# A change to a kernel

A Trainium2 kernel in raw Bass. Each change is traced through the code before it is run; then its result is given, and at the end why.

## The inputs

From the reference program:

~~~python
D_MODEL = 1024
BATCH = 1
SEQ = 512
DEPTH = 2
CHUNK = 64
N_META = 16
N_MIXERS = 2
D_FF = 4 * D_MODEL
EPS = 1e-6
M_HEADS = 8
M_DQK = D_MODEL // (2 * M_HEADS)
M_DV = D_MODEL // M_HEADS
M_QK = M_HEADS * M_DQK
M_V = M_HEADS * M_DV
M_IN = 2 * M_QK + 2 * M_V + 2 * M_HEADS
M_CHUNK = 64
A_HEADS = 8
A_DH = D_MODEL // (2 * A_HEADS)
A_DV = 2 * A_DH
Q_BLOCK = 128
SUBLN_EPS = 1e-5
N_MLSTM = (DEPTH + 1) // 2
N_DIFF = DEPTH // 2
kernel_name = "hybrid_mlstm_diffattn_stream_encoder"
_drawn_inputs = setup_inputs
def setup_inputs(seed: int = 0) -> dict:
    key = jax.random.key(seed)
    ks = jax.random.split(key, 16)
    nrm = jax.random.normal
    f32 = jnp.float32
    x = nrm(ks[0], (BATCH, SEQ, D_MODEL), f32)
    meta_tokens = nrm(ks[1], (N_META, D_MODEL), f32)
    norm_gains = 1.0 + 0.02 * nrm(ks[2], (DEPTH, 2, D_MODEL), f32)
    mlstm_w_in = nrm(ks[3], (N_MLSTM, D_MODEL, M_IN), f32) * D_MODEL ** -0.5
    ig_bias = 0.1 * nrm(ks[4], (N_MLSTM, M_HEADS), f32)
    fg_bias = jnp.linspace(3.0, 6.0, M_HEADS, dtype=f32)[None, :] + 0.1 * nrm(ks[5], (N_MLSTM, M_HEADS), f32)
    mlstm_b_gate = jnp.concatenate([ig_bias, fg_bias], axis=-1)
    mlstm_head_gain = 1.0 + 0.02 * nrm(ks[6], (N_MLSTM, M_V), f32)
    mlstm_w_out = nrm(ks[7], (N_MLSTM, M_V, D_MODEL), f32) * M_V ** -0.5
    diff_w_in = nrm(ks[8], (N_DIFF, D_MODEL, 3 * D_MODEL), f32) * D_MODEL ** -0.5
    diff_lambda = 0.1 * nrm(ks[9], (N_DIFF, 4, A_DH), f32)
    diff_head_gain = 1.0 + 0.02 * nrm(ks[10], (N_DIFF, A_HEADS * A_DV), f32)
    diff_w_out = nrm(ks[11], (N_DIFF, A_HEADS * A_DV, D_MODEL), f32) * (A_HEADS * A_DV) ** -0.5
    mlp_w_up = nrm(ks[12], (DEPTH, D_MODEL, D_FF), f32) * D_MODEL ** -0.5
    mlp_w_down = nrm(ks[13], (DEPTH, D_FF, D_MODEL), f32) * D_FF ** -0.5
    final_gain = 1.0 + 0.02 * nrm(ks[14], (D_MODEL,), f32)
    return {"x": x, "meta_tokens": meta_tokens, "norm_gains": norm_gains,
            "mlstm_w_in": mlstm_w_in, "mlstm_b_gate": mlstm_b_gate,
            "mlstm_head_gain": mlstm_head_gain, "mlstm_w_out": mlstm_w_out,
            "diff_w_in": diff_w_in, "diff_lambda": diff_lambda,
            "diff_head_gain": diff_head_gain, "diff_w_out": diff_w_out,
            "mlp_w_up": mlp_w_up, "mlp_w_down": mlp_w_down, "final_gain": final_gain}
def setup_inputs(seed=0):
    import zlib
    import numpy as np
    out = dict(_drawn_inputs(seed))
    spreads = {}
    factors = {'mlstm_head_gain': 5.08, 'diff_lambda': 8.0, 'diff_head_gain': 7.245, 'final_gain': 2.853}
    for name, (base, spread) in spreads.items():
        noise = np.random.default_rng([zlib.crc32(name.encode()), seed]).standard_normal(out[name].shape)
        drawn = base * np.exp(spread * noise) if base else spread * noise
        out[name] = __import__('jax').numpy.asarray(drawn.astype(out[name].dtype))
    for name, factor in factors.items():
        out[name] = (out[name] * factor).astype(out[name].dtype)
    return out
~~~

## The kernel

This version passes the check below. Parts that the changes do not touch are left out, as marked.

~~~python
from contextlib import ExitStack
import math
import concourse.bass as bass
from concourse import mybir
ALU = mybir.AluOpType
ACT = mybir.ActivationFunctionType
AX = mybir.AxisListType
F32 = mybir.dt.float32
F32R = mybir.dt.float32r
BF16 = mybir.dt.bfloat16
ds = bass.ds
P = 128
# ... lines 13 to 19 left out
GROUPS = FF // D
# ... lines 21 to 38 left out
PAIRS = 8 * GROUPS
def is_up(i):
    return 0 <= i < PAIRS and i % 8 < 4
def crossed(i):
    return is_up(i) and i >= PLAIN
PRODUCTS = ("A11", "A12", "S2", "S3", "S1", "S4", "A22")
def pe_order():
    for i in range(PAIRS):
# ... lines 47 to 49 left out
DONE = counted(pe_order())
READY = counted((i, e) for i in range(PAIRS) for e in (("A1", "S23", "S14", "A22") if crossed(i) else (0, 1)))
PLAINS = counted((i, m) for i in range(PAIRS) if not crossed(i) for m in range(2))
RANK = counted(i for i in range(PAIRS) if crossed(i))
N_DONE, N_READY, N_PLAIN, N_CROSSED = (len(x) for x in (DONE, READY, PLAINS, RANK))
SUMS = {"C11": 1, "U2": 2, "U3": 3, "C22": 4, "U4": 5, "C12": 6, "C21": 7}
FREED = {"A12": "C11", "S2": "U2", "S3": "U3", "S1": "U4", "S4": "C12", "A22": "C21"}
SLOT = {"A11": 0, "A12": 1, "S2": 2, "S3": 3, "S1": 4, "S4": 5, "A22": 6}
FORM = {"S1": 0, "S2": 1, "S3": 2, "A22": 3}
# ... lines 59 to 98 left out
def program(nc, a, out):
    with ExitStack() as ctx:
# ... lines 101 to 119 left out
        al = new("al", [P, CB, T], F32R)
        a_end = cursor[0]
        ring_at = cursor[0]
        wh = new("wh", [P, RING, CB, P], F32R)
        wl = new("wl", [P, RING, CB, P], F32R)
        raw = new("raw", [P, RAW, CB, 2 * P])
        tbuf = new("tbuf", [P, T])
        abuf_at = cursor[0]
        abuf = new("abuf", [P, T])
        acc = new("acc", [P, T])
        rb = new("rb", [P, T])
        ident = new("ident", [P, P])
        ones_r = new("ones_r", [P, P], F32R)
        ones = ones_r[:, :].bitcast(F32)
        head_mean = new("head_mean", [P, P], F32R)
        gains = new("gains", [P, 56])
        eps_d = new("eps_d", [P, 1])
        eps_s = new("eps_s", [P, 1])
        bias_i = new("bias_i", [HEADS, 1])
        bias_f = new("bias_f", [64, 1])
        stat = new("stat", [P, 2, 8])
        lam = new("lam", [P, 8])
        ucol = new("ucol", [P, 5, HEADS])
        arena = cursor[0]
        w0 = [arena]
        xin = place("xin", [P, 4, D], F32, w0, limit)
        meta_in = place("meta_in", [NMETA, D], F32, w0, limit)
        gain_rows = place("gain_rows", [32, P], F32, w0, limit)
        more_rows = place("more_rows", [24, P], F32, w0, limit)
        w0 = [arena]
        qkf, vf0, nf = (place(n, [P, T], F32, w0, limit) for n in ("qkf", "vf0", "nf"))
        sqh, sql = (place(n, [P, T], F32R, w0, limit) for n in ("sqh", "sql"))
        dmat = place("dmat", [P, DW], F32, w0, limit)
        phi, plo = (place(n, [P, DW], F32R, w0, limit) for n in ("phi", "plo"))
        dsum_at = w0[0]
        dsum = place("dsum", [P, T], F32, w0, limit)
        dsl = place("dsl", [P, T], F32R, [dsum_at], limit)
        dsh = place("dsh", [P, T], F32R, w0, limit)
        ks, qhs, qls, vh, vl, of, mbc, nmbc = (
            [place(f"{name}{par}", shape, dt, w0, limit) for par in range(2)]
            for name, shape, dt in (("ks", [P, T], F32R), ("qhs", [P, T], F32R), ("qls", [P, T], F32R),
                                    ("vh", [P, 5, P], F32R), ("vl", [P, 5, P], F32R), ("of", [P, T], F32), ("mbc", [P, T], F32),
                                    ("nmbc", [P, T], F32)))
        w0 = [arena]
        th = place("th", [P, 4, 4, HALF], F32R, w0, limit)
        t_at = w0[0]
        tl = place("tl", [P, 4, 4, HALF], F32R, w0, limit)
        tf = place("tf", [P, 4, 4, HALF], F32, [t_at], limit)
        r0, half_at = [ring_at], w0[0]
        hi, lo, lof = [], [], []
        for half, at in ((0, r0), (1, w0)):
            hi.append(place(f"hi{half}", [P, 28, P], F32R, at, limit))
            lo_at = at[0]
            lo.append(place(f"lo{half}", [P, 28, P], F32R, at, limit))
            lof.append(place(f"lof{half}", [P, 28, P], F32, [lo_at], limit))
        u2, u3, u4 = (place(n, [P, HALF], F32, r0, ring_at + 2 * RING * CB * P * 4) for n in ("u2", "u3", "u4"))
        tb = [tbuf, place("tbuf1", [P, T], F32, w0, limit)]
        ab = [abuf, place("abuf1", [P, T], F32, w0, limit)]
        t1 = place("t1", [P, HALF], F32, w0, limit)
        yn = [place(f"yn{q}", [P, 2, T], F32, [at + 8 * P * 4], at + 20 * P * 4)
              for q, at in enumerate((ring_at, ring_at + 28 * P * 4, half_at, half_at + 28 * P * 4))]
        w0 = [a_at]
        gx, gabs, gexp, gln, glf, gone = (place(n, [64, T], F32, w0, a_end)
                                          for n in ("gx", "gabs", "gexp", "gln", "glf", "gone"))
        gi, gb, gu, gm, gnm = (place(n, [HEADS, T], F32, w0, a_end) for n in ("gi", "gb", "gu", "gm", "gnm"))
        graw = place("graw", [P, CB, 16], F32, w0, a_end)
        gwh = place("gwh", [P, CB, 40], F32R, w0, a_end)
        gwl = place("gwl", [P, CB, 40], F32R, w0, a_end)
        lamv = place("lamv", [P, 4, DQK], F32, [arena], limit)
        w0 = [arena]
        vf1 = place("vf1", [P, T], F32, w0, limit)
        qf1 = vf1
        kf1 = place("kf1", [P, T], F32, w0, limit)
        s3 = [ring_at + 3 * CB * P * 4], [ring_at + (RING + 3) * CB * P * 4]
        qm = [[place(f"qm0{c}", [P, X], F32R, s3[0], limit) for c in range(2)],
              [place(f"qm1{c}", [P, X], F32R, w0, limit) for c in range(2)]]
        qst = [[place(f"qst0{c}", [P, X], F32R, s3[1], limit) for c in range(2)],
               [place(f"qst1{c}", [P, X], F32R, w0, limit) for c in range(2)]]
        z6 = [a_at + 6 * T * 4], [a_at + (CB + 6) * T * 4]
        khm = [[place(f"khm0{c}", [P, T], F32R, z6[0], a_end) for c in range(2)],
               [place(f"khm1{c}", [P, T], F32R, w0, limit) for c in range(2)]]
        klh = [[place(f"klh0{c}", [P, T], F32R, z6[1], a_end) for c in range(2)],
               [place(f"klh1{c}", [P, T], F32R, w0, limit) for c in range(2)]]
        vth1 = [place(f"vth1{par}", [P, 4, P], F32R, w0, limit) for par in range(2)]
        vtl1 = [place(f"vtl1{par}", [P, 4, P], F32R, w0, limit) for par in range(2)]
        vmeta = [place(f"vmeta{par}", [96, P], F32R, w0, limit) for par in range(2)]
        att_at = w0[0]
        ath = place("ath", [P, 4, X], F32R, w0, limit)
        atl = place("atl", [P, 4, X], F32R, w0, limit)
        att_meta = place("att_meta", [96, X], F32R, w0, limit)
        w0_mask = [att_at]
        qmask = place("qmask", [P, X], F32, w0_mask, limit)
        kmask = place("kmask", [P, T], F32, w0_mask, limit)
        attn = place("attn", [P, 4, T], F32, w0, limit)
        es = [[place("e00", [P, T], F32, w0, limit), place("e01", [P, T], F32, w0, limit)],
              [tbuf, place("e11", [P, T], F32, w0, limit)]]
        zf = place("zf", [P, X], F32, w0, limit)
        sqh1 = place("sqh1", [P, X], F32R, w0, limit)
        sql1 = place("sql1", [P, X], F32R, [abuf_at + 4 * NMETA], limit)
        hg = place("hg", [P, CB, X], F32, [y_at], y_end)
        fin = place("fin", [P, 4, D], F32, [arena], limit)
        ps = ctx.enter_context(nc.psum_tensor("ps", [P, 8, 512], F32))
        gate_rows = nc.dram_tensor("gate_rows", [2 * HEADS, T], F32).ap()
        def sem(name):
            return ctx.enter_context(nc.semaphore(name))
        def sems(names):
            return [sem(n) for n in names.split()]
        raw_in = [sem(f"raw_in{i}") for i in range(RAW)]
        mrow_in = [sem(f"mrow_in{i}") for i in range(2)]
        nrow_in = [sem(f"nrow_in{i}") for i in range(2)]
        small_in, gains_in, more_in, meta_come, lamv_in, m_sent, nm_sent, out_sent = sems("small_in gains_in more_in meta_come lamv_in m_sent nm_sent out_sent")
        ones_made, consts, ident_made, gain_t, gain_rd, gw_zero, gwh_done, gw_ready = sems(
            "ones_made consts ident_made gain_t gain_rd gw_zero gwh_done gw_ready")
        x_t, hx_rd, meta_t0, hm_rd = sems("x_t hx_rd meta_t0 hm_rd")
        split_hi, split_lo, unit_done, evac = sems("split_hi split_lo unit_done evac")
        h_ready, yh_done, y_ready, sq_done, acc_done, sum_done, ln_done, rb_ready = sems(
            "h_ready yh_done y_ready sq_done acc_done sum_done ln_done rb_ready")
        sqa_done, ah_done, a_ready = sems("sqa_done ah_done a_ready")
        m_raw = [sem(f"m_raw{i}") for i in range(RAW)]
        m_hi, m_lo, s_made, m_done, c_done, m_relu, m_evac = sems("m_hi m_lo s_made m_done c_done m_relu m_evac")
        yn_done, t_made, th_done, tl_done, y2_hi, y2_lo, t1_done = sems("yn_done t_made th_done tl_done y2_hi y2_lo t1_done")
        gate_mm, gate_dve, gate_act, u_t, ucol_rd = sems("gate_mm gate_dve gate_act u_t ucol_rd")
        sq_hi, sq_lo, sq_hi1, sq_lo1 = sems("sq_hi sq_lo sq_hi1 sq_lo1")
        p_done, ph_done, vh_done, vl_done = sems("p_done ph_done vh_done vl_done")
        stack_hi, stack_lo, v_t, dexp, dready, emn_done = sems(
            "stack_hi stack_lo v_t dexp dready emn_done")
        s_done, p_ready, pv_done, den_done, num_rd, den_sq, x_rd, ssq_done, t_rd = sems(
            "s_done p_ready pv_done den_done num_rd den_sq x_rd ssq_done t_rd")
        dsum_first, dsum_done, dsh_done, dsl_done = sems("dsum_first dsum_done dsh_done dsl_done")
        lsig, w_done, hln_done, e_done, rs_rd, z_mul, zh_rd, z_ready = sems(
            "lsig w_done hln_done e_done rs_rd z_mul zh_rd z_ready")
        x_in = [sem(f"x_in{i}") for i in range(4)]
        unit_in = [sem(f"unit_in{i}") for i in range(3)]
        half_in = sem("half_in")
        qhi_done, qlo_done, khi_done, klo_done, v_t1, vt_rd1, meta_t, meta_rd = sems(
            "qhi_done qlo_done khi_done klo_done v_t1 vt_rd1 meta_t meta_rd")
        pv_done1, pv_rd1, ssq_done1, hln_done1, rs_rd1, z_mul1, zh_rd1 = sems(
            "pv_done1 pv_rd1 ssq_done1 hln_done1 rs_rd1 z_mul1 zh_rd1")
        sc_done = [sem(f"sc_done{c}") for c in range(2)]
        max_done = [sem(f"max_done{c}") for c in range(2)]
        exp_done = [sem(f"exp_done{c}") for c in range(2)]
        rden_rd, e1_rd, attn_rd, at_t, at_rd, atl_rd = sems("rden_rd e1_rd attn_rd at_t at_rd atl_rd")
        mask_base, mask_half, mask_made, qm_done, vtl_rd1, metal_rd, vm_rd1, vm_dup, meta_dup = sems(
            "mask_base mask_half mask_made qm_done vtl_rd1 metal_rd vm_rd1 vm_dup meta_dup")
        lam_dve, lam_act = sems("lam_dve lam_act")
        hg_done, fsum, fln, frs, fmul_act, fmul_dve = sems("hg_done fsum fln frs fmul_act fmul_dve")
        out_t = [sem(f"out_t{i}") for i in range(2)]
        w_in0, w_in1 = a["mlstm_w_in"][0], a["diff_w_in"][0]
        w_out0, w_out1 = a["mlstm_w_out"][0], a["diff_w_out"][0]
        def columns(w, c0, n):
            return w.rearrange("(k p) m -> p k m", p=P)[:, :, ds(c0, n)]
        def halves(t):
            return t.rearrange("p (s n) -> p s n", s=2)
        def banks(u, spans):
            b = 2 * (u % 2)
            return ps[:, b:b + 2, 0:HALF] if len(spans) == 2 else ps[:, u % 4, 0:X]
        def tokens(t, spans):
            return halves(t) if len(spans) == 2 else t[:, NMETA:T]
        def mlp_shape(layer):
            return (0, HALF) if layer == 0 else (NMETA, X // 2)
        def slots(i, m):
            return slice(20 * m, 20 * m + CB)
        def plain_bank(layer, i, m):
            k = 2 * (i % 8) + m
            if is_up(i):
                return UP_BANKS[layer][k]
            k -= 8
            if layer == 0:
                return 4 + 2 * m
            return LAST_BANKS[k] if i >= PAIRS - 4 else 4 + k % 4
        def plain_out(layer, i, m):
            b = plain_bank(layer, i, m)
            return ps[:, b:b + 2, 0:HALF] if layer == 0 else ps[:, b, 0:X]
        def last_use(i, item):
            p = i - 2
            if crossed(p):
                return DONE[p, item]
            return DONE[p, 1 if item in ("S4", "A22") else 0]
        def last_plain_use(i, m):
            p = i - 2
            if crossed(p):
                return DONE[p, "A22" if m else "A12"]
            return DONE[p, m]
        block = ctx.enter_context(nc.Block())
        @block.sync
        def _(sp):
# ... lines 306 to 343 left out
                for j in range(2):
                    load(j, columns(w, 512 + 256 * j, 256), base + 4 + 2 * j - 2)
            def mlp(layer):
                up = a["mlp_w_up"][layer]
                down = a["mlp_w_down"][layer].rearrange("(g k p) m -> g p k m", k=CB, p=P)
                for i in range(PAIRS):
                    g, j = i // 8, i % 4
                    if i < 2:
                        sp.wait_ge(split_lo, (U_OUT0, U_OUT1)[layer] + (6, 8)[i])
                    else:
                        sp.wait_ge(m_lo, layer * N_READY + READY[i - 2, "A22" if crossed(i - 2) else 1])
                    src = columns(up, g * D + 256 * j, 256) if is_up(i) else down[g, :, :, 256 * j:256 * j + 256]
                    sp.dma_start(raw[:, i % 2, :, :], src).then_inc(m_raw[i % 2], 16)
            head0(0, None)
            with sp.Fori(1, HEADS) as i:
                head0(i, i * 3 - 2)
            out_weights(w_out0, U_OUT0)
            mlp(0)
            for j in range(3):
                sp.wait_ge(m_lo, READY[PAIRS - 2 + j // 2, 1])
                sp.dma_start(raw[:, j // 2, :, P * (j % 2):P * (j % 2) + P], columns(w_in1, D * j, P)).then_inc(unit_in[j], 16)
            with sp.Fori(1, HEADS) as i:
                for j in range(3):
                    load_unit(j, columns(w_in1, i * P + D * j, P), i * 3 + (U_IN1 + j - 2))
            out_weights(w_out1, U_OUT1)
            mlp(1)
            for i in range(4):
                sp.wait_ge(fmul_act, i + 1)
                sp.wait_ge(fmul_dve, i + 1)
                sp.dma_start(out[0, P * i:P * (i + 1), :], fin[:, i, :]).then_inc(out_sent, 16)
            sp.wait_ge(out_sent, 4 * 16)
        @block.gpsimd
        def _(pool):
            nc.gpsimd.memset(ones, 1.0).then_inc(ones_made, 1)
            pool.wait_ge(ones_made, 1)
            nc.gpsimd.affine_select(out=ident[:, :], in_=ones, compare_op=ALU.is_equal, fill=0.0, base=0,
                                    pattern=[[-1, P]], channel_multiplier=1).then_inc(ident_made, 1)
            nc.gpsimd.memset(gwh[:, :, :].bitcast(F32), 0.0).then_inc(gw_zero, 1)
            nc.gpsimd.memset(gwl[:, :, :].bitcast(F32), 0.0).then_inc(gw_zero, 1)
            nc.gpsimd.memset(eps_d[:, :], EPS).then_inc(consts, 1)
            nc.gpsimd.memset(eps_s[:, :], SUBLN_EPS).then_inc(consts, 1)
            nc.gpsimd.memset(head_mean[:, :].bitcast(F32), 1.0 / P).then_inc(consts, 1)
            pool.wait_ge(consts, 3)
            for par in range(2):
                nc.gpsimd.memset(qls[par][64:128, :].bitcast(F32), 0.0).then_inc(consts, 1)
            pool.wait_ge(consts, 5)
            for c in range(1, CB):
                pool.wait_ge(sq_done, c + 1)
                wait(pool, acc_done, c if c > 1 else 0)
                nc.gpsimd.tensor_tensor(acc[:, :], abuf[:, :] if c == 1 else acc[:, :], (abuf, tbuf)[c % 2][:, :],
                                        ALU.add).then_inc(acc_done, 2 if c == 1 else 1)
            nc.gpsimd.memset(gone[:, :], 1.0).then_inc(consts, 1)
            pool.wait_ge(consts, 6)
            pool.wait_ge(gate_dve, 8)
            pool.dma_start(gate_rows[0:HEADS, :], gm[:, :]).then_inc(m_sent, 16)
            pool.wait_ge(gate_dve, 10)
            pool.dma_start(gate_rows[HEADS:2 * HEADS, :], gnm[:, :]).then_inc(nm_sent, 16)
            pool.wait_ge(m_sent, 16)
            def m_row(n, p):
                pool.dma_start(mbc[p][:, :], gate_rows[ds(n, 1), :].broadcast_to([P, T])).then_inc(mrow_in[p], 16)
            def nm_row(n, p):
                pool.dma_start(nmbc[p][:, :], gate_rows[ds(n + HEADS, 1), :].broadcast_to([P, T])).then_inc(nrow_in[p], 16)
            def step0(hd, par, pair):
                n1, n2 = hd + 1, hd + 2
                if exists(n2):
                    wait(pool, dexp, n1)
                    m_row(n2, par)
                if exists(n1):
                    pool.wait_ge(dexp, n1 + 1)
                    for c0, w in DIAG:
                        blk = dmat[0:w, c0:c0 + w]
                        last = nc.gpsimd.affine_select(out=blk, in_=blk, compare_op=ALU.is_ge, fill=0.0, base=0,
                                                       pattern=[[1, w]], channel_multiplier=-1)
                    last.then_inc(dready, 1)
                if exists(n2):
                    if isinstance(hd, int) and n2 == 0:
                        pool.wait_ge(nm_sent, 16)
                    wait(pool, x_rd, n1)
                    nm_row(n2, par)
            for hd in range(-2, HEADS):
# ... lines 424 to 430 stand in the diff
                nc.gpsimd.memset(vmeta[par][:, :].bitcast(F32), 0.0).then_inc(mask_made, 1)
            pool.wait_ge(mask_base, 1)
            nc.gpsimd.affine_select(out=qmask[0:64, :], in_=qmask[0:64, :], compare_op=ALU.is_ge, fill=0.0, base=0,
                                    pattern=[[1, X]], channel_multiplier=-P)
            nc.gpsimd.affine_select(out=kmask[0:64, :], in_=kmask[0:64, :], compare_op=ALU.is_ge, fill=0.0,
                                    base=-NMETA - 64, pattern=[[1, T]], channel_multiplier=-P).then_inc(mask_base, 1)
            pool.wait_ge(mask_base, 2)
            nc.gpsimd.affine_select(out=qmask[0:64, :], in_=qmask[0:64, :], compare_op=ALU.is_ge, fill=0.0, base=63,
                                    pattern=[[-1, X]], channel_multiplier=P)
            nc.gpsimd.affine_select(out=kmask[0:64, :], in_=kmask[0:64, :], compare_op=ALU.is_ge, fill=0.0,
# ... lines 441 to 446 stand in the diff
                    nc.gpsimd.tensor_copy(khm[par][c][b1:b1 + 64, :], kmask[b1:b1 + 64, :]).then_inc(mask_made, 1)
            pool.wait_ge(mask_made, 10)
            nc.gpsimd.memset(att_meta[:, :].bitcast(F32), 0.0).then_inc(mask_made, 1)
            with pool.Fori(0, HEADS) as i:
                pool.wait_ge(sq_hi1, i + 1)
                nc.gpsimd.tensor_tensor(sql1[:, :], abuf[:, NMETA:T], sqh1[:, :].bitcast(F32),
                                        ALU.subtract).then_inc(sq_lo1, 1)
        @block.scalar
        def _(act):
            def copy(o, i, scale=1.0):
                return nc.scalar.activation(o, i, ACT.Copy, scale=scale)
            def split(u, k, layer):
                if k % 2 == 0:
                    o = u - (U_OUT0, U_OUT1)[layer]
                    act.wait_ge(raw_in[k // 2], 32 * layer + 16 + 16 * (o == 6) if k == 2 else 16 * layer + 16)
                wait(act, unit_done, u - RING + 1)
                copy(wh[:, k, :, :], raw[:, k // 2, :, P * (k % 2):P * (k % 2) + P]).then_inc(split_hi, 1)
            def split_unit(u, j, layer, head):
                act.wait_ge(unit_in[j], head * 16 + (CAME[layer][j] + 1) * 16)
                if layer == 0 and j == 0:
                    act.wait_ge(half_in, head * 16 + 16)
                wait(act, unit_done, u - 2)
                copy(wh[:, j, :, :], raw[:, j // 2, :, P * (j % 2):P * (j % 2) + P]).then_inc(split_hi, 1)
            def norm_prep(n, b, spans):
                t0 = spans[0][0]
                copy(yh[:, b, t0:T], h[:, b, t0:T], gains[:, 8 * n + b:8 * n + b + 1]).then_inc(yh_done, 1)
                wait(act, acc_done, 8 * n + b if n > 0 else b - 1)
                sq = tbuf if n == 0 and b % 2 else abuf
                nc.scalar.activation(sq[:, t0:T], h[:, b, t0:T], ACT.Square).then_inc(sq_done, 1)
            def norm_factor(n, spans, bank=B_SUM):
                act.wait_ge(sum_done, n + 1)
                src = ps[:, bank:bank + 2, 0:HALF] if len(spans) == 2 else ps[:, bank, 0:X]
                nc.scalar.activation(tokens(rb[:, :], spans), src, ACT.Ln, bias=eps_d[:, 0:1], scale=1.0 / D).then_inc(ln_done, 1)
                act.wait_ge(ln_done, n + 1)
                nc.scalar.activation(tokens(rb[:, :], spans), tokens(rb[:, :], spans), ACT.Exp, scale=-0.5).then_inc(rb_ready, 1)
            nc.scalar.preload_act_table_set("natural_log_exp_and_others")
            act.dma_start(gain_rows[:, :], a["norm_gains"].rearrange("l n (c p) -> (l n c) p", p=P)).then_inc(gains_in, 16)
            act.dma_start(meta_in[:, :], a["meta_tokens"]).then_inc(meta_come, 16)
            for n, (name, first) in enumerate((("mlstm_head_gain", "l"), ("diff_head_gain", "l"), ("final_gain", ""))):
                src = a[name].rearrange("l (c p) -> (l c) p" if first else "(c p) -> c p", p=P)
                act.dma_start(more_rows[8 * n:8 * n + 8, :], src).then_inc(more_in, 16)
            act.wait_ge(meta_t0, 1)
            copy(h[:, :, 0:NMETA], ps[:, 7, 0:P].rearrange("p (c t) -> p c t", t=NMETA)).then_inc(hm_rd, 1)
            act.wait_ge(hm_rd, 1)
            act.wait_ge(gain_rd, 1)
            for c in range(CB):
                act.wait_ge(hx_rd, c + 1)
                norm_prep(0, c, ALL)
                if c in (0, 2):
                    split_unit(c // 2, c // 2, 0, 0)
            split_unit(2, 2, 0, 0)
            norm_factor(0, ALL, 4)
            fg = slice(FG_ROW, FG_ROW + HEADS)
            act.wait_ge(gate_dve, 2)
            nc.scalar.activation(gabs[fg, :], gx[fg, :], ACT.Abs).then_inc(gate_act, 1)
            act.wait_ge(gate_act, 1)
            nc.scalar.activation(gexp[fg, :], gabs[fg, :], ACT.Exp, scale=-1.0).then_inc(gate_act, 1)
            act.wait_ge(gate_act, 2)
            nc.scalar.activation(gln[fg, :], gexp[fg, :], ACT.Ln, bias=1.0).then_inc(gate_act, 1)
            def decays(n1, par, pair):
                wait(act, dsum_done, n1)
                act.wait_ge(mrow_in[1 - par], pair * 16 + 16 * (par + 1))
                for n, (j, t0, t1, _, _) in enumerate(PIECES):
                    rows = TILES0[j][1]
                    last = nc.scalar.activation(dmat[0:rows, DCOL[n]:DCOL[n + 1]], mbc[1 - par][0:rows, t0:t1], ACT.Exp,
                                                bias=ucol[0:rows, j, ds(n1, 1)], scale=-1.0)
                last.then_inc(dexp, 1)
            def row(par, pair):
                act.wait_ge(nrow_in[1 - par], pair * 16 + 16 * (par + 1))
                nc.scalar.activation(nmbc[1 - par][:, :], nmbc[1 - par][:, :], ACT.Exp, scale=2.0).then_inc(emn_done, 1)
            def step0(hd, par, pair):
                n1, nxt = hd + 1, exists(hd + 1)
                first = isinstance(hd, int) and hd < 0
                if exists(hd):
                    wait(act, pv_done, hd)
                    for n, (c0, c1) in enumerate(P_CUTS):
                        act.wait_ge(p_done, hd * len(P_CUTS) + (n + 1))
                        rows = 16 if c0 == D_FULL else P
                        copy(phi[0:rows, c0:c1], dmat[0:rows, c0:c1]).then_inc(ph_done, 1)
                if nxt and not first:
# ... lines 527 to 593 left out
            def plain_hi(layer, i, m):
                act.wait_ge(m_raw[i % 2], 16 * (PAIRS // 2 * layer + i // 2 + 1))
                if i >= 2:
                    act.wait_ge(m_done, layer * N_DONE + last_plain_use(i, m))
# ... lines 598 to 610 left out
            def mlp(layer, spans):
                t0, w = mlp_shape(layer)
                mid = t0 + w
                items, ranks, norm = layer * N_DONE, layer * N_CROSSED, 2 * layer + 1
                def form_hi(i, group):
                    act.wait_ge(s_made, 4 * (ranks + RANK[i] - 1) + (3 if group == "S23" else 4))
                    act.wait_ge(m_done, items + last_use(i, "S3" if group == "S23" else "S4"))
                    rows = slice(8, 16) if group == "S23" else slice(16, 24)
                    copy(hi[1 - i % 2][:, rows, :], lof[1 - i % 2][:, rows, :]).then_inc(m_hi, 1)
                def natural_hi(i, both):
                    act.wait_ge(m_raw[i % 2], 16 * (PAIRS // 2 * layer + i // 2 + 1))
                    act.wait_ge(m_done, items + last_use(i, "A12" if both else "A22"))
# ... lines 623 to 626 left out
                def snap(i):
                    act.wait_ge(m_done, items + DONE[i, "A11"])
# ... lines 629 to 653 left out
                def finish(i, m):
                    if is_up(i):
                        squares(i, m)
                    elif i >= PAIRS - 4:
                        last_down(i, m)
                def scaled_hi(q):
                    act.wait_ge(yn_done, 8 * layer + 8)
                    act.wait_ge(m_done, items + DONE[3, 1])
# ... lines 662 to 666 left out
                for i in range(PAIRS):
# ... lines 668 to 683 left out
                    elif 1 <= i < PAIRS - 1:
                        plain_hi(layer, i + 1, 1)
                    if not crossed(i):
                        if layer == 0 and i == PAIRS - 1:
                            act.wait_ge(m_done, DONE[i, 0])
# ... lines 689 to 696 left out
                    if i + 2 < PAIRS:
# ... lines 698 to 701 left out
                    elif layer == 0 and i == PAIRS - 1:
# ... lines 703 to 706 left out
                finish(PAIRS - 1, 1)
# ... lines 708 to 711 left out
            act.wait_ge(m_done, N_DONE)
# ... lines 713 to 821 left out
        def _(dve):
# ... lines 823 to 1006 left out
            def mlp(layer, spans):
                t0, w = mlp_shape(layer)
                mid = t0 + w
                items, ranks, norm = layer * N_DONE, layer * N_CROSSED, 2 * layer + 1
                gain = lambda kb: gains[:, 8 * norm + kb:8 * norm + kb + 1]
                def form(i, name, after):
# ... lines 1013 to 1018 left out
                    if name == "S1":
                        if i in (8, 9):
                            dve.wait_ge(y2_lo, 4 * layer + 4)
                        dve.wait_ge(m_raw[i % 2], 16 * (PAIRS // 2 * layer + i // 2 + 1))
                    wait(dve, s_made, after and made + after)
                    dve.wait_ge(m_done, items + last_use(i, name))
# ... lines 1025 to 1031 left out
                def natural_lo(i, both):
                    dve.wait_ge(m_hi, layer * N_READY + READY[i, "A1" if both else "A22"])
# ... lines 1034 to 1038 left out
                def total(i, name):
# ... lines 1040 to 1042 left out
                    if name == "C11":
                        dve.wait_ge(m_done, items + DONE[i, "A12"])
# ... lines 1045 to 1047 left out
                    elif name == "U2":
                        dve.wait_ge(m_done, items + DONE[i, "S2"])
                        wait(dve, c_done, base)
                        o, x, y = u2[:, 0:w], t1[:, 0:w], p("S2")
                    elif name == "U3":
                        dve.wait_ge(m_done, items + DONE[i, "S3"])
                        dve.wait_ge(c_done, base + SUMS["U2"])
                        o, x, y = u3[:, 0:w], u2[:, 0:w], p("S3")
                    elif name == "C22":
                        dve.wait_ge(m_done, items + DONE[i, "S1"])
# ... lines 1058 to 1062 left out
                    elif name == "C12":
                        dve.wait_ge(m_done, items + DONE[i, "S4"])
                        dve.wait_ge(c_done, base + SUMS["U4"])
                        o, x, y = tb[0][:, second], u4[:, 0:w], p("S4")
                    else:
                        dve.wait_ge(m_done, items + DONE[i, "A22"])
                        dve.wait_ge(c_done, base + SUMS["U3"])
                        o, x, y = tb[1][:, first], u3[:, 0:w], p("A22")
# ... lines 1071 to 1075 left out
                def evacuate(i, m):
                    dve.wait_ge(m_done, items + DONE[i, m])
# ... lines 1078 to 1087 left out
                    if i >= PAIRS - 4:
# ... lines 1089 to 1126 left out
                for i in range(PAIRS):
# ... lines 1128 to 1148 left out
                    elif 1 <= i < PAIRS - 1:
# ... lines 1150 to 1152 left out
                    if layer == 0 and i == PAIRS - 1:
# ... lines 1154 to 1172 left out
                    elif i + 2 < PAIRS:
                        plain_lo(layer, i + 2, 0)
                    elif layer == 0 and i == PAIRS - 1:
# ... lines 1176 to 1187 left out
                evacuate(PAIRS - 1, 1)
# ... lines 1189 to 1318 left out
        def _(pe):
# ... lines 1320 to 1483 left out
            def mlp(layer, spans):
                t0, w = mlp_shape(layer)
                mid = t0 + w
                items, ranks, norm = layer * N_DONE, layer * N_CROSSED, 2 * layer + 1
                ready, plains = layer * N_READY, layer * N_PLAIN
                u_out = (U_OUT0, U_OUT1)[layer]
                def plain(i, m):
# ... lines 1491 to 1498 left out
                    if crossed(i - 1) and m == 0:
                        pe.wait_ge(c_done, 7 * ranks + summed(i - 1, "U3" if layer == 1 and i == PAIRS - 4 else "U2"))
                    if layer == 1 and i in (PAIRS - 4, PAIRS - 3):
                        pe.wait_ge(c_done, 7 * ranks + summed(PAIRS - 5, (("U3", "U4"), ("C12", "C21"))[i - PAIRS + 4][m]))
# ... lines 1503 to 1513 left out
                    last.then_inc(m_done, 1)
                def product(i, name):
                    n = 7 * (i % 8) + PRODUCTS.index(name)
                    bank = n % 8
                    if name in ("A11", "S2", "S1", "A22"):
                        group = {"A11": "A1", "S2": "S23", "S1": "S14", "A22": "A22"}[name]
# ... lines 1520 to 1545 left out
                    last.then_inc(m_done, 1)
                for i, item in pe_order():
                    if item in (0, 1):
# ... lines 1549 to 1551 left out
                        k = 2 * (i - PAIRS + 4) + item
# ... lines 1553 to 1732 left out
~~~

## The check

Each version is built for the chip and then run in the instruction-level simulator with its race detector on. The run must end, and the outputs must be finite and agree with the reference within bounds. A version can fail by a data race, a semaphore race, a deadlock, NaN or inf, wrong values, a read of memory that it has not written, or a refusal by the build. The simulator fills memory that was never written with NaN and refuses most reads of bytes that still belong to an earlier tile.

## Change 1, to the kernel above

~~~diff
--- before.py
+++ after.py
@@ -424,7 +424,7 @@
                 step0(hd, hd % 2, hd // 2)
             pool.wait_ge(z_ready, HEADS)
             pool.dma_start(lamv[:, :, :], a["diff_lambda"][0:1].broadcast_to([P, 4, DQK])).then_inc(lamv_in, 16)
-            pool.wait_ge(m_done, N_DONE)
+            pool.wait_ge(m_done, DONE[PAIRS - 5, "A22"])
             nc.gpsimd.memset(qmask[0:64, :], NEG)
             nc.gpsimd.memset(kmask[0:64, :], 1.0).then_inc(mask_base, 1)
             for par in range(2):
@@ -441,6 +441,8 @@
                                     base=NMETA + P - 1, pattern=[[-1, T]], channel_multiplier=P).then_inc(mask_base, 1)
             pool.wait_ge(mask_half, 1)
             for par in (1, 0):
+                if par == 0:
+                    pool.wait_ge(m_done, N_DONE)
                 for c in range(2):
                     b1 = 64 - 64 * c
                     nc.gpsimd.tensor_copy(qm[par][c][b1:b1 + 64, :], qmask[b1:b1 + 64, :]).then_inc(mask_made, 1)
~~~

### Trace

1. Hunk 1 lowers the pool wait ahead of the `qmask` and `kmask` memsets from `m_done >= N_DONE` to `DONE[PAIRS - 5, "A22"]`. The `vmeta` memsets and the affine_selects follow it. Hunk 2 adds `pool.wait_ge(m_done, N_DONE)` before the `par == 0` copies into `qm`/`khm`. The `par == 1` copies then run on the early wait plus `mask_base` and `mask_half`. No shape, bank or increment changes.

2. Does the key exist? `GROUPS` = 4096/1024 = 4, so `PAIRS` = 32 and `PAIRS - 5` = 27. 27 % 8 = 3 makes it an up pair. The tensor queue waits on `summed(PAIRS - 5, ... "C12", "C21")`, names that only crossed pairs have, so `(27, "A22")` is a legal key. Pairs 28 to 31 have 28 % 8 = 4 to 7: down pairs, not crossed, each with items 0 and 1. `DONE[27, "A22"]` counts before the products that consume pair 27's result.

3. Where do the masks lie? T = 528, X = 512, HALF = 264. In float offsets per partition from `arena`, the attention list gives:
 - `vf1` 0-528, `kf1` 528-1056
 - `qm1*` 1056-2080, `qst1*` 2080-3104
 - `khm1*` 3104-4160, `klh1*` 4160-5216
 - `vth1` 5216-6240, `vtl1` 6240-7264
 - `vmeta` 7264-7520
 - `att_at` = 7520, so `qmask` 7520-8032 and `kmask` 8032-8560

4. What does the MLP keep there? `w0 = [arena]`; `th` is 4·4·264 = 4224 floats, at 0-4224. `tl` is 4224-8448, with `tf` on the same bytes. `hi[1]` starts at 8448, so its slot 0 is 8448-8576. Hence `qmask` lies wholly inside `tl`/`tf`, and `kmask` covers the rest of `tl` plus 112 of the 128 floats of `hi[1]` slot 0. `vmeta` is inside `tl` as well.

5. Are those bytes dead once pair 27's A22 product is done? 4224 floats are 8 blocks of 528 tokens, one group's activations. If the first free index is the pair j, j = 3 is `tl` offset 3168-4224, or 7392-8448 in the arena: pair 27's own part. Its C21 sum is only formed after the wait `dve.wait_ge(m_done, items + DONE[i, "A22"])`, the very count the pool now waits for. The relu and the split into `tf`/`tl` follow that sum, so they come after the increment the pool acts on. The body writing `tl` is left out; the names `t_made`, `th_done`, `tl_done` and the shapes carry its role. Nothing in the printed pool code waits on any of these before the memsets.

6. The `hi[1]` overlap tests the same point independently of `tl`'s index order. `slots(i, m)` is `slice(20 * m, 20 * m + CB)`, so item 0 of an odd plain pair takes rows 0-7 of `hi[1]`. Pairs 29 and 31 are plain and odd. `plain_hi` for 31 waits on `last_plain_use(31, 0)` = `DONE[29, 0]`, after pair 27. So the scalar engine writes slot 0, and the tensor engine reads it for 31's item 0, while `memset(kmask[0:64, :], 1.0)` needs only the earlier count. Both touch partitions 0-63. This is unordered on printed lines alone.

7. Partition range: the memsets cover 0:64 only, yet MLP operands span all 128, so the overlap remains. The `vmeta` memsets cover 96 partitions of `tl`.

8. The `par == 1` copies: `qm1*` 1056-2080 and `khm1*` 3104-4160 are inside `th`, the stationary or moving operand of down pairs 28-31. They wait on `mask_half`, whose increment is left out; whether it closes this place is not visible. It comes after the memsets in any case. The `par == 0` targets, in the ring and at `a_at`, are guarded by the new wait.

9. Could the new waits hang or meet mixed increments? `m_done` comes from the tensor queue alone in the printed lines and rises monotonically; layer 0's products do not need the pool's masks. The added wait is reachable. The pool's earlier `z_ready` wait precedes the MLP and orders nothing here. No deadlock and no semaphore race show.

10. Weighing: the mask writes against `hi[1]` slot 0 and against `tl` are unordered on every schedule, and the race detector should report that before any final comparison. Corrupted down-projection operands, even if the timing makes them wrong, come later. The forecast is a data race on the memory shared by `qmask`/`kmask` and the last down products' operands.

Verdict before the run: it fails with a data race (chance of passing: 3 in 100).

### Result

The version failed with a data race.

~~~text
RaceCondition: Single-core race (core 0)
WRITE(kmask_165) without proper synchronization with prior op READ(hi1_109) which is PE instruction #4567, but this WRITE is only synchronized with PE instructions through #4563.
Prior Instruction I-9474 :  PE Matmult out=[dt.float32@ps_set+2560:[[4096, 128], [1, 264]]] in=[dt.float32r@al_53_set+264:[[4224, 128], [1, 264]], dt.float32r@hi1_109_set:[[3584, 128], [1, 128]]] start_tensor_calc=False stop_tensor_calc=False tile_size=(128, 128) tile_position=(0, 0) 
Current Instruction I-550 :  PL Memset out=[dt.float32@kmask_165_set:[[528, 64], [1, 528]]] mode=Const constant=1065353216  update:S[mask_base]++1
~~~

## Trying a fix

Step 6 found it: the WRITE is the `kmask` memset, I-550, ordered only through PE #4563; the READ, PE #4567, takes `hi1` slot 0. The repair chosen here ends both masks by float 8448 while their overlay stays `ath`. Moving `vtl1` supplies that and keeps the early wait.

~~~diff
--- before.py
+++ after.py
@@ -202,5 +202,4 @@
                [place(f"klh1{c}", [P, T], F32R, w0, limit) for c in range(2)]]
         vth1 = [place(f"vth1{par}", [P, 4, P], F32R, w0, limit) for par in range(2)]
-        vtl1 = [place(f"vtl1{par}", [P, 4, P], F32R, w0, limit) for par in range(2)]
         vmeta = [place(f"vmeta{par}", [96, P], F32R, w0, limit) for par in range(2)]
         att_at = w0[0]
@@ -208,4 +207,5 @@
         atl = place("atl", [P, 4, X], F32R, w0, limit)
         att_meta = place("att_meta", [96, X], F32R, w0, limit)
+        vtl1 = [place(f"vtl1{par}", [P, 4, P], F32R, w0, limit) for par in range(2)]
         w0_mask = [att_at]
         qmask = place("qmask", [P, X], F32, w0_mask, limit)
~~~

The masks move to 6496-7536 and `vmeta` to 6240-6496, clear of `hi[1]`. `att_meta` stays behind `N_DONE`; `vtl1` gets 11104-12128, and from `attn` on nothing moves, so the total holds. The `th`/`tl` shapes suggest operands of crossed products only, likely dead after pair 27. The chief risks are left-out late uses of them and left-out waits guarding the moved `vtl1`. Together these leave a pass likely. Chance of passing: 82 in 100.

The patched version passed the check.

The run confirms that ending both masks before float 8448 removes the reported race; the patched version was not run on a chip. The patch cures the fault and gives up nothing of the change: the early wait and the `par == 1` copies stay. That `th`/`tl` are likely dead after pair 27 was a guess at left-out lines, and so was the guarding of the moved `vtl1`; no race was reported at either. The printed lines show no other place to mend.

## Why change 1 failed

The rule comes from the code and the message: a write into reused memory must be ordered behind every earlier read and write of the same bytes. Before the change the `N_DONE` wait protected them; the lowered wait covers pairs only up to 27. A chip could be harmed: the Trainium skill's overview calls unsynchronised access by parallel engines a real hazard, and 1.0 could replace weights on partitions 0-63.

The trace in hindsight. Step 6 decided it, with the offsets of steps 3 and 4. It has the parity wrong, though: "item 0 of an odd plain pair takes rows 0-7 of `hi[1]`" goes against `hi[1 - i % 2]` in `form_hi`. The pairs at slot 0 are likely 28 and 30, not 29 and 31; both follow pair 27, so the conclusion stands.

Step 5 is false: `tl` as "one group's activations" and "pair 27's own part". The message's matmul takes its moving operand from `al`; `th`/`tl`, shaped `[P, 4, 4, HALF]`, are likely the four input sums of the crossed products, last used by pair 27.

Step 8 is likely false too: `th` as "operand of down pairs 28-31". Step 10 repeats it: "against `tl` are unordered on every schedule". The patched version keeps the early wait and still puts `qmask`, `kmask` and `vmeta` in `tl` and the `par == 1` copies in `th`, and no race was reported. For `th` this proves less, because the line that increments `mask_half` is left out and may order those copies later.

Steps 5 and 8 rested on left-out bodies.

To carry over. When a wait before a write into reused memory is moved earlier, add up the new buffer's end as well as its start: here 112 floats ran past the dead `tl` into weights still being read.
